# A change to a kernel

A Trainium2 kernel in Tile. Each change is traced through the code before it is run; then its result is given, and at the end why.

## The inputs

From the reference program:

~~~python
D_MODEL = 1024
BATCH = 1
SEQ = 512
DEPTH = 1
CHUNK = 64
LEFT_CHUNKS = 8
BAND = LEFT_CHUNKS + 1
N_HEADS = 16
HEAD_DIM = 64
D_ATTN = N_HEADS * HEAD_DIM
MAX_REL = 128
D_RNN = D_MODEL
N_RG_BLOCKS = 16
RG_BLOCK = D_RNN // N_RG_BLOCKS
CONV_W = 4
RG_C = 8.0
D_FF = ((8 * D_MODEL // 3 + 255) // 256) * 256
IN_COLS = 3 * D_ATTN + 2 * D_RNN + 2 * D_MODEL
EPS = 1e-6
NEG_INF = -1e30
kernel_name = "hybrid_chunked_attn_rglru_gated_block"
_drawn_inputs = setup_inputs
def setup_inputs(seed: int = 0) -> dict:
    key = jax.random.key(seed)
    ks = jax.random.split(key, 20)
    L = DEPTH
    def nrm(k, shape, fan_in):
        return jax.random.normal(k, shape, jnp.float32) * (fan_in ** -0.5)
    x = jax.random.normal(ks[0], (BATCH, SEQ, D_MODEL), jnp.float32)
    norm_mix_g = 1.0 + 0.05 * jax.random.normal(ks[1], (L, D_MODEL), jnp.float32)
    w_in = nrm(ks[2], (L, D_MODEL, IN_COLS), D_MODEL)
    b_merge = 0.01 * jax.random.normal(ks[3], (L, 2 * D_MODEL), jnp.float32)
    rel_table = 0.5 * jax.random.normal(ks[4], (L, N_HEADS, 2 * MAX_REL + 1), jnp.float32)
    w_attn_out = nrm(ks[5], (L, D_ATTN, D_MODEL), D_ATTN)
    conv_w = nrm(ks[6], (L, CONV_W, D_RNN), CONV_W)
    conv_b = 0.01 * jax.random.normal(ks[7], (L, D_RNN), jnp.float32)
    w_rg_r = nrm(ks[8], (L, N_RG_BLOCKS, RG_BLOCK, RG_BLOCK), RG_BLOCK)
    b_rg_r = 0.01 * jax.random.normal(ks[9], (L, D_RNN), jnp.float32)
    w_rg_i = nrm(ks[10], (L, N_RG_BLOCKS, RG_BLOCK, RG_BLOCK), RG_BLOCK)
    b_rg_i = 0.01 * jax.random.normal(ks[11], (L, D_RNN), jnp.float32)
    u = jax.random.uniform(ks[12], (L, D_RNN), jnp.float32, 0.9, 0.999)
    a0 = u ** (1.0 / RG_C)
    rg_lambda = jnp.log(a0) - jnp.log1p(-a0)
    w_rnn_out = nrm(ks[13], (L, D_RNN, D_MODEL), D_RNN)
    w_o = nrm(ks[14], (L, D_MODEL, D_MODEL), D_MODEL)
    norm_ffn_g = 1.0 + 0.05 * jax.random.normal(ks[15], (L, D_MODEL), jnp.float32)
    w_ffn_in = nrm(ks[16], (L, D_MODEL, 2 * D_FF), D_MODEL)
    w_ffn_out = nrm(ks[17], (L, D_FF, D_MODEL), D_FF)
    final_norm_g = 1.0 + 0.05 * jax.random.normal(ks[18], (D_MODEL,), jnp.float32)
    return {"x": x, "norm_mix_g": norm_mix_g, "w_in": w_in, "b_merge": b_merge,
            "rel_table": rel_table, "w_attn_out": w_attn_out, "conv_w": conv_w,
            "conv_b": conv_b, "w_rg_r": w_rg_r, "b_rg_r": b_rg_r, "w_rg_i": w_rg_i,
            "b_rg_i": b_rg_i, "rg_lambda": rg_lambda, "w_rnn_out": w_rnn_out, "w_o": w_o,
            "norm_ffn_g": norm_ffn_g, "w_ffn_in": w_ffn_in, "w_ffn_out": w_ffn_out,
            "final_norm_g": final_norm_g}
def setup_inputs(seed=0):
    import zlib
    import numpy as np
    out = dict(_drawn_inputs(seed))
    spreads = {}
    factors = {'norm_mix_g': 2.9,
     'b_merge': 25.827,
     'conv_b': 3.199,
     'b_rg_r': 38.212,
     'b_rg_i': 34.542,
     'norm_ffn_g': 4.39}
    for name, (base, spread) in spreads.items():
        noise = np.random.default_rng([zlib.crc32(name.encode()), seed]).standard_normal(out[name].shape)
        drawn = base * np.exp(spread * noise) if base else spread * noise
        out[name] = __import__('jax').numpy.asarray(drawn.astype(out[name].dtype))
    for name, factor in factors.items():
        out[name] = (out[name] * factor).astype(out[name].dtype)
    return out
~~~

## The kernel

This version passes the check below. Parts that the changes do not touch are left out, as marked.

~~~python
from contextlib import ExitStack
import concourse.bass as bass
import concourse.tile as tile
from concourse import mybir
from concourse._compat import with_exitstack
from concourse.masks import make_identity
F32 = mybir.dt.float32
F32R = mybir.dt.float32r
AF = mybir.ActivationFunctionType
ALU = mybir.AluOpType
PSUM = bass.MemoryType.PSUM
P = 128
D = 1024
S = 512
KT = D // P
NT = S // P
# ... lines 17 to 21 left out
EPS = 1e-6
# ... lines 23 to 25 left out
C_Q, C_K, C_V, C_XR, C_GR, C_GA, C_GB = (i * D for i in range(7))
# ... lines 27 to 36 left out
def block_kernel(ctx: ExitStack, tc: tile.TileContext, x, norm_mix_g, w_in, b_merge, rel_table,
# ... lines 38 to 41 left out
    def pool_of(name, bufs=1, side="left"):
        return tc.tile_pool(name=name, bufs=bufs, side=side, reuse_waits="tile")
    def opened(name, bufs=1, side="left"):
# ... lines 45 to 48 left out
    cp = ctx.enter_context(pool_of("cp"))
    cp.tile([P, 8], F32, name="cp_fill")
# ... lines 51 to 53 left out
    nm_stack, nm = opened("norm")
    rnn_stack, rnp = opened("rnn", 1, "right")
    qk_stack, qkp = opened("qk", 3, "right")
    z_stack, zp = opened("z", 1, "right")
    rw2_stack, rw2 = opened("rw2", 2, "right")
    ps = ctx.enter_context(tc.tile_pool(name="ps", bufs=2, space=PSUM))
# ... lines 60 to 88 left out
    def plan_qk(pr):
        plan(f"qk{pr}", cols(w_in, C_Q + pr * P, P), cols(w_in, C_K + pr * P, P))
# ... lines 91 to 129 left out
    whole, every = slice(0, CW), slice(0, S)
# ... lines 131 to 136 left out
        at = rows + k * P
        raw = out_raw_home(name) if name[:2] == "fo" else wp.tile([P, n, wide], F32, tag="raw", bufs=3, name=f"raw_{name}_{k}")
        to = 0
# ... lines 140 to 151 left out
        pl, bufs = (out_room[0], 2) if n % 5 in (2, 4) else (wp, 3)
# ... lines 153 to 155 left out
        pl, bufs = (wp, 4) if n % 7 in (1, 2, 3, 4) else (out_room[0], 3)
# ... lines 157 to 180 left out
    def out_add(kind, g, after=None):
        if after is not None:
            cell = cp.tile([P, NT], F32, tag="lsum", bufs=2, name=f"cell_{kind}_{g[0]}")
# ... lines 184 to 186 left out
        tc.keep_in_program_order(pool.dma_start(out=out_t[kind, g[0]][0][:], in_=what, accum_op=ALU.add, max_dma_last_dim=4096))
# ... lines 188 to 221 left out
        return lambda part, k, at=every: hl[:, part, k, at]
# ... lines 223 to 225 left out
        at = kh * S + u * CW
# ... lines 227 to 253 left out
    kept_sums = {(w, n): dr.tile([2, P, D], F32, name=f"{w}_t{n}") for w, n in (("o", 1), ("o", 2), ("f", 1), ("f", 2), ("f", 3))}
    kept_parts = {(w, n): dr.tile([2, P, 2 * D], F32, name=f"{w}_hl{n}") for w, n in (("o", 3), ("o", 4), ("f", 4))}
    def kept_block(dst, w, kh, half, u):
        at = kh * S + u * CW
        sp.dma_start(out=dst, in_={"o": w_o, "f": w_ffn_in}[w][at:at + CW, half * S:half * S + S].rearrange("(k p) e -> p k e", p=P))
    def sums_kept(pl, w, u):
# ... lines 260 to 270 left out
        for n, hi, lo in ((3, tiles[1], tiles[0]), (4, tiles[3], tiles[2])):
# ... lines 272 to 275 left out
            for part, o in enumerate((hi, lo)):
                sp.dma_start(out=kept_parts[w, n][u][:, part * D:(part + 1) * D], in_=f(o).rearrange("p k e -> p (k e)"))
    o_room = []
    def kept_weights(w, kind):
        if (w, kind) == ("f", "t4"):
            hl = [[sums_room.tile([P, 2, S], F32R, tag=f"t{1 + u}{part}", bufs=1, name=f"whl_f_t4_{u}{part}") for part in range(2)]
                  for u in range(2)]
            for u in range(2):
                for part in range(2):
                    ins = sp.dma_start(out=f(hl[u][part][:]).rearrange("p k e -> p (k e)"), in_=kept_parts[w, 4][u][:, part * D:(part + 1) * D])
# ... lines 286 to 288 left out
        pl, bufs = (o_room[0], 2) if w == "o" and kind in ("w11", "t2", "t4") else (wp, 4)
# ... lines 290 to 309 left out
        pl, bufs = (room[0], 1) if f_loads[0] % 4 == 0 and room else (wp, 3)
        raw = pl.tile([P, 2, S], F32, tag="raw", bufs=bufs, name=f"raw_{unit}_{kind}_{kh}{side}{u}")
        at, col = kh * S + u * CW, "gu".index(unit[1]) * DFF + int(unit[2]) * 2 * S + side * wide
        for to, n, of in (((0, 2 * P, P), (2 * P, P, 0)) if by_features(unit) and side else ((0, wide, 0),)):
# ... lines 314 to 382 left out
    def project(o, whl, c, xs, lo=0, hi=S):
        n = len(xs)
        for k in range(n):
            at = slice(c * P, (c + 1) * P)
            mm3(o[:, lo:hi], whl(0, k, at), whl(1, k, at),
                xs[k][:, 0, lo:hi], xs[k][:, 1, lo:hi], k == 0, k == n - 1)
    xt = [nm.tile([P, D], F32, name=f"x{t}") for t in range(NT)]
    for t in range(2):
        sp.dma_start(out=xt[t][:], in_=x[t * P:(t + 1) * P, :])
# ... lines 392 to 396 left out
    gm_r = nm.tile([8, P], F32, name="gm_r")
    act.dma_start(out=gm_r[:], in_=norm_mix_g.rearrange("(t p) -> t p", p=P))
    ident = cp.tile([P, P], F32, name="ident")
    make_identity(nc, ident[:])
    eps_t = cp.tile([P, 1], F32, name="eps_t")
    dve.memset(eps_t[:], EPS)
    warm = cp.tile([P, 1], F32, name="warm")
# ... lines 404 to 406 left out
    for t in range(2, NT):
        sp.dma_start(out=xt[t][:], in_=x[t * P:(t + 1) * P, :])
    load("gr0", 0)
    wrg_raw = nm.tile([P, 8, 2, 64], F32, name="wrg_raw")
# ... lines 411 to 414 left out
    vr = nm.tile([NV, P], F32, name="vr")
    pool.dma_start(out=vr[V_CW:V_CW + 32, :], in_=conv_w.rearrange("w (t p) -> (w t) p", p=P))
    for at, vec, n in ((V_CB, conv_b, 8), (V_BR, b_rg_r, 8), (V_LAM, rg_lambda, 8), (V_BM, b_merge, 16),
                       (V_GF, norm_ffn_g, 8)):
# ... lines 419 to 422 left out
    tab = nm.tile([HEADS, 2 * MAXREL + 1], F32, name="tab")
    act.dma_start(out=tab[:], in_=rel_table)
    def rstd(ssq, name):
        sd = cp.tile([P, 1], F32, tag="sd", bufs=4, name=f"sd_{name}")
        act.activation(sd[:], ssq, AF.Sqrt, bias=eps_t[:], scale=1.0 / D)
        rs = cp.tile([P, 1], F32, tag="rs", bufs=4, name=f"rs_{name}")
        dve.reciprocal(rs[:], sd[:])
        return rs
    def norm_half(pl, src, ssq, g, dst, half, name, whole_of, then=None, between=None, order=(0, 2, 4, 6), banks=None):
        xs = []
        for i in range(2):
            t = 2 * half + i
            rs = rstd(ssq[t], f"{name}{t}")
            xsc = pl.tile([P, D], F32, tag="xs", bufs=2, name=f"xs_{name}{t}")
            dve.tensor_scalar(xsc[:], src[t][:], rs[:, 0:1], None, ALU.mult)
            xs.append(xsc)
        if then:
            act.activation(warm[:], rs[:], then)
        for jp in order:
            if between:
                between(jp)
            pts = (banks(jp) if banks else
                   [ps.tile([P, 256], F32, tag=tag, bufs=2, name=f"pt_{name}{half}_{jp + j}") for j, tag in enumerate("ts")])
            pts = [pt[:, 0:256] for pt in pts]
            for i in range(2):
                for j in range(2):
                    pe.transpose(pts[j][:, i * P:(i + 1) * P], xs[i][:, (jp + j) * P:(jp + j + 1) * P], ident[:])
            parted = dst(jp, 0, half) is not None
            if parted:
                for j in range(2):
                    act.activation(dst(jp + j, 0, half), pts[j], AF.Identity, scale=g[:, jp + j:jp + j + 1])
                for j in range(2):
                    dve.scalar_tensor_tensor(dst(jp + j, 1, half), pts[j], g[:, jp + j:jp + j + 1],
                                             f(dst(jp + j, 0, half)), ALU.mult, ALU.subtract)
            for j in range(2):
                if parted:
                    pool.tensor_add(whole_of(jp + j, half), f(dst(jp + j, 0, half)), f(dst(jp + j, 1, half)))
                else:
                    act.activation(whole_of(jp + j, half), pts[j], AF.Identity, scale=g[:, jp + j:jp + j + 1])
    def features(pl, tag, name):
        t = pl.tile([P, KT, 2, S], F32R, tag=tag, name=name)
        return t, [t[:, k] for k in range(KT)]
    gm_p = ps.tile([P, S], F32, tag="s", bufs=2, name="gm_p")
    pe.transpose(gm_p[:, 0:8], gm_r[:], ident[0:8, 0:8])
    gm = cp.tile([P, 8], F32, name="gm")
    xn_all, xnT = features(xnp, "xn", "xnT")
    vc = cp.tile([P, NV], F32, name="vc")
    hb = cp.tile([P, 32], F32, name="hb")
    gf = vc[:, V_GF:V_GF + 8]
    def vectors():
        vp = ps.tile([P, S], F32, tag="t", bufs=2, name="vp")
        pe.transpose(vp[:, 0:NV], vr[:], ident[0:NV, 0:NV])
        dve.tensor_copy(vc[:], vp[:, 0:NV])
        pool.tensor_scalar(hb[:, 0:16], vc[:, V_BR:V_BR + 16], 0.5, None, ALU.mult)
        pool.tensor_scalar(hb[:, 16:32], vc[:, V_BM:V_BM + 16], 0.5, None, ALU.mult)
    def softplus_neg():
        lam = vc[:, V_LAM:V_LAM + 8]
        al = cp.tile([P, 8], F32, name="sp_al")
        act.activation(al[:], lam, AF.Abs)
        e = cp.tile([P, 8], F32, name="sp_e")
        act.activation(e[:], al[:], AF.Exp, scale=-1.0)
        e2 = cp.tile([P, 8], F32, name="sp_e2")
        dve.tensor_scalar(e2[:], e[:], 2.0, None, ALU.add)
        r = cp.tile([P, 8], F32, name="sp_r")
        dve.reciprocal(r[:], e2[:])
        s = cp.tile([P, 8], F32, name="sp_s")
        pool.tensor_mul(s[:], e[:], r[:])
        s2 = cp.tile([P, 8], F32, name="sp_s2")
        pool.tensor_mul(s2[:], s[:], s[:])
        poly = cp.tile([P, 8], F32, name="sp_p")
        pool.tensor_scalar(poly[:], s2[:], 1.0 / 17, 1.0 / 15, ALU.mult, ALU.add)
        for c in (13, 11, 9, 7, 5, 3):
            pool.tensor_mul(poly[:], poly[:], s2[:])
            pool.tensor_scalar(poly[:], poly[:], 1.0 / c, None, ALU.add)
        pool.tensor_mul(poly[:], poly[:], s2[:])
        pool.tensor_scalar(poly[:], poly[:], 1.0, None, ALU.add)
        pool.tensor_mul(poly[:], poly[:], s[:])
        neg = cp.tile([P, 8], F32, name="sp_n")
        pool.tensor_scalar(neg[:], lam, -1.0, 0.0, ALU.mult, ALU.max)
        pool.tensor_scalar(poly[:], poly[:], 2.0, None, ALU.mult)
        pool.tensor_add(neg[:], poly[:], neg[:])
        sp2 = cp.tile([P, 8], F32, name="sp2")
        pool.tensor_scalar(sp2[:], neg[:], 2.0, None, ALU.mult)
        sp4 = cp.tile([P, 8], F32, name="spm4")
        pool.tensor_scalar(sp4[:], neg[:], -4.0, None, ALU.mult)
        return sp2, sp4
# ... lines 509 to 529 stand in the diff
            act.activation(dst, src, AF.Copy, scale=rs[:, i:i + 1])
# ... lines 531 to 538 stand in the diff
            scaled_rows(half, 1, xs, rs, at)
        return xs, rs
    def scaled_rest(half, xs, rs):
        scaled_rows(half, 0, xs, rs, high)
        scaled_rows(half, 1, xs, rs, high, act)
    def turned(half, xs, jp):
        pts = [ps.tile([P, 256], F32, tag=tag, bufs=2, name=f"pt_mix{half}_{jp}{tag}") for tag in "ts"]
        for i in range(2):
            for j in range(2):
                pe.transpose(pts[j][:, i * P:(i + 1) * P], xs[i][:, (jp + j) * P:(jp + j + 1) * P], ident[:])
        for j in range(2):
            act.activation(part_of(jp + j, 0, half), pts[j][:], AF.Identity, scale=gm[:, jp + j:jp + j + 1])
        for j in range(2):
            dve.scalar_tensor_tensor(part_of(jp + j, 1, half), pts[j][:], gm[:, jp + j:jp + j + 1],
                                     f(part_of(jp + j, 0, half)), ALU.mult, ALU.subtract)
    def part_of(k, part, half):
        return xnT[k][:, part, half * 256:half * 256 + 256]
    def chunk_in_parts(name):
        tiles = [wp.tile([P, 2, 4, CW], F32R, tag="whl", bufs=4, name=f"whl_{name}_{k}") for k in (0, 4)]
        def part(k, n, eng):
            if (name, k - k % 4) not in raws:
                load(name, k - k % 4)
            at = slice(k % 4, k % 4 + n)
            hi, lo, src = tiles[k // 4][:, 0, at], tiles[k // 4][:, 1, at], raws[name, k - k % 4][:, at]
            act.activation(hi, src, AF.Copy)
            eng.tensor_sub(lo, src, f(hi))
            if at.stop == 4:
                raws.pop((name, k - k % 4))
        made.append(lambda part_, k, at: tiles[k // 4][:, part_, k % 4, at])
        return part
    first = {}
    def first_half(name, ks, tied=False):
        for c in range(2):
            if (name, c) not in first:
                first[name, c] = mm_tile(f"po_{name}_{c}")
        for k in ks:
            for c in range(2):
                at = slice(c * P, (c + 1) * P)
                whl = made[index[name]]
                mm3(first[name, c][:, 0:256], whl(0, k, at), whl(1, k, at),
                    xnT[k][:, 0, 0:256], xnT[k][:, 1, 0:256], k == 0, k == KT - 1, tied=tied)
    def first_pair(name, k0):
        for c in range(2):
            if (name, c) not in first:
                first[name, c] = mm_tile(f"po_{name}_{c}")
        for xp, kinds in ((0, (0, 1)), (1, (0,))):
            for k in (k0, k0 + 1):
                for wpart in kinds:
                    for c in range(2):
                        ins = pe.matmul(first[name, c][:, 0:256], made[index[name]](wpart, k, slice(c * P, (c + 1) * P)),
                                        xnT[k][:, xp, 0:256], start=k + xp + wpart == 0, stop=k + xp == KT)
                        tc.keep_in_program_order(ins)
    wrg = rw2.tile([P, 2, 8, P], F32R, bufs=1, name="wrg")
    def gate_weights():
        raw = wrg_raw[:].rearrange("p t a e -> p t (a e)")
        act.activation(wrg[:, 0], raw, AF.Copy)
        pool.tensor_sub(wrg[:, 1], raw, f(wrg[:, 0]))
    with tc.manual_schedule(engines={mybir.EngineType.Activation, mybir.EngineType.DVE, mybir.EngineType.Pool}):
        xs, rs = scaled_first(0)
        xr0 = chunk_in_parts("xr0")
        xr0(0, 2, dve)
        act.copy(gm[:], gm_p[:, 0:8])
        turned(0, xs, 0)
        first_pair("xr0", 0)
        scaled_rest(0, xs, rs)
        xr0(2, 2, dve)
        turned(0, xs, 2)
        first_pair("xr0", 2)
        xr0(4, 2, dve)
        turned(0, xs, 4)
        first_pair("xr0", 4)
        gr0 = chunk_in_parts("gr0")
        xr0(6, 2, dve)
        turned(0, xs, 6)
# ... lines 613 to 620 stand in the diff
        turned(1, xs, 0)
        first_half("gr0", range(7, 8), True)
        turned(1, xs, 2)
        vectors()
        sp2, spm4 = softplus_neg()
        turned(1, xs, 4)
        turned(1, xs, 6)
    ext = nm.tile([HEADS, 640], F32, tag="junk", bufs=1, name="ext")
    ext_d = dr.tile([HEADS, 640], F32, name="ext_d")
    pool.tensor_copy(ext[:, 0:384], tab[:, 256:257].to_broadcast([HEADS, 384]))
    pool.tensor_copy(ext[:, 384:640], tab[:, 255::-1])
    act.dma_start(out=ext_d[:], in_=ext[:])
    def bias_tile(h):
        b = aw.tile([P, S], F32, tag="bias", bufs=2, name=f"bias{h}")
        src = ext_d[h:h + 1, 0:S]
        band = bass.AP(tensor=src.tensor, offset=src.offset, ap=[[1, P], [1, S]])
        sp.dma_start(out=b[:], in_=band)
        pool.memset(b[64:128, 448:512], NEG)
        return b
    nm_stack.close()
    rw_stack, rw = opened("rw", 2)
    ob_stack, obp = opened("ob", 1)
    u_pairs = []
    def conv_in(j, po_xr):
        xc = rw.tile([P, S], F32, tag="xc", name=f"xc{j}")
        tap = vc[:, V_CW + 24 + j:V_CW + 25 + j]
        act.activation(xc[:], po_xr[:], AF.Identity, bias=vc[:, V_CB + j:V_CB + j + 1], scale=tap)
        return xc
    def conv_taps(j, po_xr, xc):
        for d in range(1, 4):
            at = V_CW + 8 * (3 - d) + j
            dve.scalar_tensor_tensor(xc[:, d:S], po_xr[:, 0:S - d], vc[:, at:at + 1], xc[:, d:S], ALU.mult, ALU.add)
    def conv_out(j, xc):
        xch = rw2.tile([P, 2, S], F32R, tag="xch", name=f"xch{j}")
        act.activation(xch[:, 0], xc[:], AF.Copy)
        pool.tensor_sub(xch[:, 1], xc[:], f(xch[:, 0]))
        return xch
    def rnn_conv(j, po_xr):
        xc = conv_in(j, po_xr)
        conv_taps(j, po_xr, xc)
        return xc, conv_out(j, xc)
    def gelu_in(j, po_gr):
        g = rw.tile([P, S], F32, tag="g", name=f"g{j}")
        act.activation(g[:], po_gr[:], AF.Square, scale=(GELU_C * GELU_A) ** 0.5)
        dve.scalar_tensor_tensor(g[:], g[:], GELU_C, po_gr[:], ALU.add, ALU.mult)
        return g
    def gelu_out(g, po_gr):
        act.activation(g[:], g[:], AF.Tanh)
        dve.scalar_tensor_tensor(g[:], g[:], 1.0, po_gr[:], ALU.add, ALU.mult)
    def rnn_gelu(j, po_gr):
        g = gelu_in(j, po_gr)
        gelu_out(g, po_gr)
        return g
    def rnn_gate_products(j, xch, tag):
        pos = [ps.tile([P, S], F32, tag=tag, bufs=4 if tag == "mm" else 2, name=f"rg{j}_{n}") for n in range(2)]
        for n, (wp_, xp) in enumerate(((0, 0), (1, 0), (0, 1))):
            for po, rows in zip(pos, (slice(0, HD), slice(HD, P))):
                ins = pe.matmul(po[:], wrg[rows, wp_, j], xch[rows, xp], start=n == 0, stop=n == 2)
                if j == n == 0:
                    tc.keep_in_program_order(ins)
        return pos
    def rnn_gates(j, xc, pos, g):
        gates = []
        for n in range(2):
            gt = rw.tile([P, S], F32, tag=f"gt{n}", bufs=(2, 3)[n], name=f"gt{j}_{n}")
            for blk, po in enumerate(pos):
                at = (blk + n) % 2 * HD
                act.activation(gt[blk * HD:blk * HD + HD], po[at:at + HD], AF.Tanh,
                               bias=hb[at:at + HD, 8 * n + j:8 * n + j + 1], scale=0.5)
            gates.append(gt)
        tr, ti = gates
        if j % 2 == 0:
            u_pairs.append(rw.tile([P, 2, S], F32, tag="u", bufs=2, name=f"u{j}"))
        u = u_pairs[-1][:, j % 2]
        act.activation(u, tr[:], AF.Tanh, bias=sp2[:, j:j + 1], scale=sp2[:, j:j + 1])
        act.activation(tr[:], tr[:], AF.Exp, bias=spm4[:, j:j + 1], scale=spm4[:, j:j + 1])
        dve.scalar_tensor_tensor(u, tr[:], 1.0, u, ALU.add, ALU.mult)
        a = rw.tile([P, S], F32, tag="a", bufs=3, name=f"a{j}")
        pool.tensor_scalar(a[:], u, -1.0, 1.0, ALU.mult, ALU.add)
        dve.scalar_tensor_tensor(u, u, 2.0, u, ALU.subtract, ALU.mult)
        dve.scalar_tensor_tensor(ti[:], ti[:], 1.0, xc[:], ALU.add, ALU.mult)
        return j, u, a, ti, g
    def rnn_scan(j, u, a, ti, g):
        dve.scalar_tensor_tensor(ti[:], ti[:], 0.5, u, ALU.mult, ALU.mult)
        dve.tensor_tensor_scan(u, a[:], ti[:], 0.0, ALU.mult, ALU.add)
        dve.scalar_tensor_tensor(u, u, 0.5, g[:], ALU.mult, ALU.mult)
# ... lines 707 to 781 left out
    def halves(e):
        own, other = slice(e * HD, e * HD + HD), slice(HD - e * HD, 2 * HD - e * HD)
        return own, other
    qk = {}
    def qk_pool(pr):
        return aw if pr % 2 else qkp
    def q_tile(pr):
        po = mm_tile(f"po_q{pr}")
        project(po, weights(f"qk{pr}"), 0, xnT)
        q = qk_pool(pr).tile([P, 2, S], F32R, tag="qk", bufs=1, name=f"q{pr}")
        for e in range(2):
# ... lines 793 to 795 left out
            dve.scalar_tensor_tensor(blocks(q[other, e]), src, 0.125, blocks(f(q[own, e])), ALU.mult, ALU.subtract)
        qk[pr] = [q]
    def k_tile(pr):
        po = mm_tile(f"po_k{pr}")
        project(po, weights(f"qk{pr}"), 1, xnT)
# ... lines 801 to 808 left out
        qk[pr].append(kk)
# ... lines 810 to 819 left out
    def x_sums():
# ... lines 821 to 832 left out
        add, sub = dve.tensor_add, dve.tensor_sub
        chain(s, (add, x_block(1, 0, 0), x_block(1, 1, 0)), (add, x_block(1, 0, 1)), (add, x_block(1, 1, 1)))
# ... lines 835 to 837 left out
        chain(s3, (sub, x_block(0, 0, 0), x_block(1, 0, 0)), (add, x_block(0, 0, 1)), (sub, x_block(1, 0, 1)))
        chain(s, (sub, x_block(0, 1, 0), s), (add, x_block(0, 1, 1)))
# ... lines 840 to 898 left out
    def scores(h):
        pr, e = divmod(h, 2)
        q, kk = qk[pr]
        bias = bias_tile(h)
        lsum = cp.tile([P, NT], F32, tag="lsum", bufs=2, name=f"l{h}")
        nmax = cp.tile([P, NT], F32, tag="nmax", bufs=2, name=f"m{h}")
        rl = cp.tile([P, NT], F32, tag="rl", bufs=2, name=f"rl{h}")
        prob = [aw2.tile([P, (qb + 1) * P], F32, tag=f"p{qb}", name=f"p{h}_{qb}") for qb in range(NT)]
        low = ps.tile([P, S], F32, tag="s", bufs=2, name=f"s{h}_01")
        scs = [low[:, 0:P], low[:, 256:512], mm_tile(f"s{h}_2"), ps.tile([P, S], F32, tag="s", bufs=2, name=f"s{h}_3")]
        def products(qb):
# ... lines 910 to 912 left out
            if qb == 0:
                pe.matmul(low[:, 0:2 * P], qs, kk[:, :, e, 0:P], start=True, stop=True, skip_group_check=True)
# ... lines 915 to 918 left out
        for qb in range(NT):
# ... lines 920 to 923 left out
            if qb == 0:
                dve.tensor_add(prob[0][:], low[:, 0:P], bias[:, S - P:S])
                src = low[:, P:2 * P]
            dve.tensor_tensor_reduce(prob[qb][:], src, prob[0][:] if qb == 0 else bias[:, S - w:S], -1.0, 3e38, ALU.add, ALU.min, nmax[:, qb:qb + 1])
            act.activation(prob[qb][:], prob[qb][:], AF.Exp, bias=nmax[:, qb:qb + 1], scale=-1.0, accum_out=lsum[:, qb:qb + 1])
        dve.reciprocal(rl[:], lsum[:])
        for qb in range(NT):
            eng = dve if qb == NT - 1 and h % 4 == 1 and h > 1 else pool
            eng.tensor_scalar(prob[qb][:], prob[qb][:], rl[:, qb:qb + 1], 1.0, ALU.mult, ALU.mult)
# ... lines 933 to 977 left out
    for j in range(KT):
# ... lines 979 to 984 left out
        dve.scalar_tensor_tensor(zB[j], zB[j], 1.0, po[:], ALU.add, ALU.mult)
# ... lines 986 to 1004 left out
    low_, high_ = slice(0, 256), slice(256, S)
    for j in range(KT):
        py = mm_tile(f"po_ya{j}")
        project(py, weights(f"ya{j - j % 2}", 2 if j >= 4 else 1), j % 2, aT)
        dve.scalar_tensor_tensor(ta[j], ta[j], 1.0, py[:], ALU.add, ALU.mult)
        dve.tensor_add(ta[j], ta[j], zB[j])
        at = low_ if j < 4 else every
# ... lines 1012 to 1030 left out
    ht = [hp.tile([P, D], F32, name=f"h{t}") for t in range(NT)]
# ... lines 1032 to 1043 left out
    q2 = [cp.tile([P, 2], F32, name=f"hsq2_{t}") for t in range(NT)]
    def o_product(banks, kind, rows, start):
        w = weights(f"o_{kind}", 2)
        src, kh, half = m_rows[rows]
        for a in range(2):
            toks = slice(half * 256 + a * P, half * 256 + (a + 1) * P)
# ... lines 1050 to 1052 left out
    def o_add(banks, half, cc, last=False):
        for a in range(2):
            t = 2 * half + a
            hs = ht[t][:, cc * S:(cc + 1) * S]
            ins = dve.scalar_tensor_tensor(hs, banks[a][:], 0.5, hs, ALU.mult, ALU.add)
            if half == a == cc == 0 and not last:
                tc.keep_in_program_order(ins)
            if last:
                junk = tg_.tile([P, S], F32, tag="tg", name=f"hj{t}_{cc}")
                act.activation(junk[:], hs, AF.Square, accum_out=q2[t][:, cc:cc + 1])
    def o_rows(half):
        for a in range(2):
            t = 2 * half + a
            q = cp.tile([P, 1], F32, tag="ssq", bufs=4, name=f"hsq{t}")
            dve.tensor_reduce(q[:], q2[t][:], mybir.AxisListType.X, ALU.add)
# ... lines 1068 to 1105 left out
    def f_product(banks, unit, kind, start, ahead=1, of=(0, 1), ks=range(4)):
# ... lines 1107 to 1109 left out
        for a in of:
            at = slice(a * P, (a + 1) * P)
            for k in ks:
                mm3(banks[a], src[:, 0, k, at], src[:, 1, k, at], w(0, k), w(1, k), start and k == 0, k == 3, parts=True)
    def f_product_by_features(banks, unit, kind, start, ahead=1):
# ... lines 1115 to 1117 left out
        for c in range(f_side(unit) // P):
            at = slice(c * P, (c + 1) * P)
# ... lines 1120 to 1134 left out
    def gated(unit, half, side, banks, keep=None):
# ... lines 1136 to 1223 left out
    for unit in f_units[1:]:
        n, last = int(unit[2]), unit == f_units[-1]
        product = f_product_by_features if by_features(unit) else f_product
        if by_features(unit) and unit[1] == "g":
            for i in range(8, FT // 2):
                act_tile(i)
            toks = (slice(0, 256), slice(256, S))
# ... lines 1231 to 1237 left out
        after = {"w11": x1[0][:, 0:1], "t1": z1[0][:, 0:1], "t2": x2[0][:, 0:1], "w22": x2[1][:, 0:1]}
# ... lines 1239 to 1270 left out
    osq = [cp.tile([P, 4], F32, name=f"osq{t}") for t in range(NT)]
# ... lines 1272 to 1294 left out
    def out_pair(o, t, i, w, start=False, at=every):
        for c in range(2):
            toks = slice(t * P, (t + 1) * P)
            mm3(o, actT[2 * i + c][0][:, toks], actT[2 * i + c][1][:, toks], w(0, c, at), w(1, c, at),
                start and c == 0, False, parts=True)
    def out_block(o, lhs, which, a, w, k, start, at=every):
        toks = slice(a * P, (a + 1) * P)
        mm3(o, lhs[:, which, 0, toks], lhs[:, which, 1, toks], w(0, k, at), w(1, k, at), start, False, parts=True)
    def h_add(cc, t, po, at=every, less=False):
        hs = ht[t][:, cc * S + at.start:cc * S + at.stop]
        (dve.tensor_sub if less else dve.tensor_add)(hs, *((hs, po) if less else (po, hs)))
    def h_sum(cc, t, po, i, at=every):
        hs = ht[t][:, cc * S + at.start:cc * S + at.stop]
        dve.tensor_add(hs, po, hs)
        junk = tg_.tile([P, S], F32, tag="tg", name=f"oj{t}_{i}")
        act.activation(junk[:, at], hs, AF.Square, accum_out=osq[t][:, i:i + 1])
    scaled = {}
    def h_scale(cc, t, at=every):
        if t not in scaled:
            scaled[t] = ohp[0].tile([P, D], F32, tag="act", bufs=PAIR_TILES, name=f"hg{t}")
        n = slice(cc * S + at.start, cc * S + at.stop)
        dve.tensor_mul(scaled[t][:, n], ht[t][:, n], g_fin[:, n])
    parts = {}
    def out_norm(t, i):
        part = cp.tile([P, 1], F32, tag="part", bufs=5, name=f"part{t}_{i}")
        dve.tensor_scalar(part[:], osq[t][:, i:i + 1], 1.0 / D, parts[t][:, 0:1] if i else EPS, ALU.mult, ALU.add)
        parts[t] = part
    def h_norm(t, i):
        o = scaled[t]
        sd = cp.tile([P, 1], F32, tag="sd", bufs=4, name=f"osd{t}")
        act.activation(sd[:], osq[t][:, i:i + 1], AF.Sqrt, bias=parts[t][:], scale=1.0 / D)
        rs = cp.tile([P, 1], F32, tag="rs", bufs=4, name=f"ors{t}")
        dve.reciprocal(rs[:], sd[:])
        act.activation(o[:, 0:384], o[:, 0:384], AF.Copy, scale=rs[:, 0:1])
        dve.tensor_scalar(o[:, 384:], o[:, 384:], rs[:, 0:1], None, ALU.mult)
# ... lines 1330 to 1336 left out
    with tc.manual_schedule(engines={mybir.EngineType.PE, mybir.EngineType.DVE, mybir.EngineType.Activation}):
# ... lines 1338 to 1417 left out
        if plain[:-2]:
            h_add(1, 3, po[3][:, CW:S], slice(CW, S))
# ... lines 1420 to 1422 left out
        g_fin = acp.tile([P, D], F32, tag="act", bufs=13, name="g_fin")
# ... lines 1424 to 1448 left out
    with tc.manual_schedule(engines={mybir.EngineType.PE, mybir.EngineType.DVE}):
        pieces = [*((t, every) for t in range(3)), (3, slice(0, CW)), (3, slice(CW, S))]
        last = bank("t", "po_last")
        for n, (t, at) in enumerate(pieces):
# ... lines 1453 to 1471 left out
def kernel(**inputs):
# ... lines 1473 to 1483 left out
    args.append(nc.dram_tensor("out_0_dram", (S, D), F32, kind="ExternalOutput").ap())
# ... lines 1485 to 1487 left out
    return r.results[0]["out_0_dram"].reshape(1, S, D)
~~~

## The check

Each version is built for the chip and then run in the instruction-level simulator with its race detector on. The run must end, and the outputs must be finite and agree with the reference within bounds. A version can fail by a data race, a semaphore race, a deadlock, NaN or inf, wrong values, a read of memory that it has not written, or a refusal by the build. The simulator fills memory that was never written with NaN and refuses most reads of bytes that still belong to an earlier tile. Tile gives a tile its slot at its first write; tiles of one tag take their slots in the order in which the code first writes them, while other ready work may be reordered; a deadlock over slots is found when the kernel is built.

## Change 1, to the kernel above

~~~diff
--- before.py
+++ after.py
@@ -509,21 +509,27 @@
     low, high = slice(0, S), slice(S, D)
     def junk_of(pl, tag, bufs, name):
         return pl.tile([P, D], F32, tag=tag, bufs=bufs, name=f"junk_{name}")
-    def rstds(half):
-        q = cp.tile([P, 4], F32, tag="ssq", bufs=4, name=f"ssq{half}")
-        sd = cp.tile([P, 2], F32, tag="sd", bufs=4, name=f"sd_mix{half}")
-        rs = cp.tile([P, 2], F32, tag="rs", bufs=4, name=f"rs_mix{half}")
-        a, b = xt[2 * half], xt[2 * half + 1]
+    def row_sums(half):
+        return (cp.tile([P, 4], F32, tag="ssq", bufs=4, name=f"ssq{half}"),
+                cp.tile([P, 2], F32, tag="sd", bufs=4, name=f"sd_mix{half}"),
+                cp.tile([P, 2], F32, tag="rs", bufs=4, name=f"rs_mix{half}"))
+    def first_sum(half, q, sd, rs):
+        a = xt[2 * half]
         junk = junk_of(nm, "junk", 1, f"a{half}")
         act.activation(junk[:], a[:], AF.Square, accum_out=q[:, 0:1])
         act.activation(sd[:, 0:1], q[:, 0:1], AF.Sqrt, bias=eps_t[:], scale=1.0 / D)
         dve.reciprocal(rs[:, 0:1], sd[:, 0:1])
+    def second_sum(half, q):
+        b = xt[2 * half + 1]
+        junk = junk_of(qkp, "qk", 1, f"c{half}")
+        dve.tensor_tensor_reduce(junk[:, high], b[:, high], b[:, high], 1.0 / D, EPS, ALU.mult, ALU.add, q[:, 2:3])
+    def root_of_second(half, q, sd):
+        b = xt[2 * half + 1]
         junk = junk_of(nm, "junk", 1, f"b{half}")
         act.activation(junk[:, low], b[:, low], AF.Square, accum_out=q[:, 1:2])
-        junk = junk_of(qkp, "qk", 1, f"c{half}")
-        dve.tensor_tensor_reduce(junk[:, high], b[:, high], b[:, high], 1.0 / D, EPS, ALU.mult, ALU.add, q[:, 2:3])
         act.activation(sd[:, 1:2], q[:, 1:2], AF.Sqrt, bias=q[:, 2:3], scale=1.0 / D)
-        return sd, rs
+    def scaled_tiles(half):
+        return [nm.tile([P, D], F32, tag="xs", bufs=2, name=f"xs_mix{2 * half + i}") for i in range(2)]
     def scaled_rows(half, i, xs, rs, at, eng=None):
         dst, src = xs[i][:, at], xt[2 * half + i][:, at]
         if eng is act:
@@ -531,8 +537,11 @@
         else:
             dve.tensor_scalar(dst, src, rs[:, i:i + 1], None, ALU.mult)
     def scaled_first(half):
-        xs = [nm.tile([P, D], F32, tag="xs", bufs=2, name=f"xs_mix{2 * half + i}") for i in range(2)]
-        sd, rs = rstds(half)
+        xs = scaled_tiles(half)
+        q, sd, rs = row_sums(half)
+        first_sum(half, q, sd, rs)
+        root_of_second(half, q, sd)
+        second_sum(half, q)
         scaled_rows(half, 0, xs, rs, low)
         dve.reciprocal(rs[:, 1:2], sd[:, 1:2])
         for at in (slice(0, 256), slice(256, S)):
@@ -613,8 +622,16 @@
         first_pair("xr0", 6)
         gr0(0, 4, dve)
         first_half("gr0", range(0, 4))
+        q, sd, rs = row_sums(1)
+        xs = scaled_tiles(1)
+        first_sum(1, q, sd, rs)
+        second_sum(1, q)
+        scaled_rows(1, 0, xs, rs, low)
         gr0(4, 4, dve)
-        xs, rs = scaled_first(1)
+        root_of_second(1, q, sd)
+        dve.reciprocal(rs[:, 1:2], sd[:, 1:2])
+        for at in (slice(0, 256), slice(256, S)):
+            scaled_rows(1, 1, xs, rs, at)
         gate_weights()
         first_half("gr0", range(4, 7))
         scaled_rest(1, xs, rs)
~~~

### Trace

1. The hunks in order.
 - Hunk 1 removes `rstds` and splits it in four. `row_sums` makes the cp tiles ssq [P,4], sd [P,2] and rs [P,2], each tag with 4 buffers. `first_sum` takes the root for row tile a. `second_sum` is the DVE half-row reduce into `q[:, 2:3]`. `root_of_second` is the Square into `q[:, 1:2]` plus the Sqrt into `sd[:, 1:2]`. `scaled_tiles` makes the two `xs` tiles.
 - Hunk 2: `scaled_first` calls the pieces in the order first_sum, root_of_second, second_sum.
 - Hunk 3: for half 1 the call of `scaled_first(1)` is written out inline, with `gr0(4, 4, dve)` moved between the first row's scaling and `root_of_second`.
 - No PSUM bank and no semaphore is named in the diff.

2. Tile creation. `row_sums` returns q, sd, rs in that order, and both call sites unpack `q, sd, rs`. Shapes, tags and buffer counts equal the removed lines. `scaled_tiles` repeats the removed list with `2 * half + i`. Tile gives slots at first write, so making xs before or after q changes nothing. Space does not grow: no tag or size is new. This closes on the new lines themselves.

3. `first_sum`, half 0: a = xt[0]. ACT squares a with `accum_out=q[:, 0:1]`, and ACT roots `q[:, 0:1]` into `sd[:, 0:1]` with bias `eps_t`. DVE takes the reciprocal into `rs[:, 0:1]`. Every operand has an earlier writer: `eps_t` by `dve.memset(eps_t[:], EPS)` and `q[:, 0:1]` by the Square just above. The first-row chain is sound.

4. The split of the second row. Who writes `q[:, 2:3]`, and who reads it? The writer is `dve.tensor_tensor_reduce(junk[:, high], ..., 1.0 / D, EPS, ALU.mult, ALU.add, q[:, 2:3])` in `second_sum`. The reader is `act.activation(sd[:, 1:2], q[:, 1:2], AF.Sqrt, bias=q[:, 2:3], scale=1.0 / D)` in `root_of_second`. In the removed `rstds` the reduce stood above this Sqrt. The order now depends on the caller.

5. Half 0 by hand, in `scaled_first(0)`, which the manual schedule calls first:
 - `first_sum(0, q, sd, rs)` writes q column 0, sd column 0 and rs column 0.
 - `root_of_second(0, q, sd)` has ACT write q column 1 over 512 elements of xt[1]; then ACT reads q columns 1 and 2 and writes sd column 1.
 - `second_sum(0, q)` has DVE write q column 2.

 At the Sqrt, columns 0 and 1 of `ssq0` are written. Column 2 has no writer yet anywhere in the code above it.

6. Could the dependency tracking still put the reduce before the Sqrt? Tile follows RAW, WAR and WAW in the order in which instructions are traced. The Sqrt is traced first as a read of `q[:, 2:3]`, with no earlier write of that column to wait on. The later reduce is a write after that read, so it waits for the Sqrt. The block is also under `tc.manual_schedule` for Activation, DVE and Pool. The order is therefore fixed against the needed one: the reduce cannot overtake the Sqrt, and the read takes bytes without this tile's data on every schedule. The engines are not racing, because the order is enforced in the wrong direction.

7. What do those bytes hold? `ssq0` is the first printed tile of tag "ssq" in cp; the other printed use, `hsq{t}`, comes far later. No printed line writes column 2 of this slot earlier, and a write to column 0 or 1 does not fill it. An fp32 tile has 4 bytes per column, so the bias reads bytes 8 to 11 of the slot's row. The simulator holds NaN in memory never written. An ACTIVATE computes func(scale * in + bias), so a NaN bias gives a NaN result: the Trainium skill's page "ScalarE: Activation LUTs" states that affine and that special inputs go to per-function results. If the read were let through, `sd[:, 1:2]` would carry the damage into `dve.reciprocal(rs[:, 1:2], sd[:, 1:2])`, and all scaled values of xt[1] would be bad.

8. The Square inside `root_of_second`: its junk is nm tag "junk" with one buffer, taken after junk a0. Both writers are ACT and no one reads junk, so the release of a0 follows its own Square. In half 0 the qkp tag "qk" junk is written on `[:, high]` alone, by DVE, and is never read. Neither blocks.

9. Half 1, hunk 3. The order is first_sum, second_sum, scaled_rows of row 0, `gr0(4, 4, dve)`, then `root_of_second(1, q, sd)`. Here the DVE reduce writes `q[:, 2:3]` before the Sqrt reads it, so the bias is this half's own value plus EPS. Column 1 is written by the Square directly above the Sqrt. The half 0 defect does not repeat.

10. xs slots in half 1. Tag xs has 2 buffers, both held by half 0. The first write of half 1 is `scaled_rows(1, 0, xs, rs, low)`. The last readers of half 0 are the transposes in `turned(0, xs, 6)`, placed earlier. The name `xs` is rebound after that call, so the old list is not needed again, and `scaled_rest(1, xs, rs)` and `turned(1, xs, ...)` use the new list. Row 0 takes slot one and row 1 slot two, in code order. No slot cycle appears.

11. Is there a wait cycle from the moved `gr0(4, 4, dve)`? ACT order: Square a1, Sqrt, gr0 Copy, Square b1, Sqrt. DVE order: reciprocal, reduce, row 0 scaling, gr0 subtraction, reciprocal, row 1 scaling. DVE's subtraction needs ACT's Copy, which stands ahead of ACT's second Sqrt. That Sqrt needs DVE's reduce, which stands ahead of the subtraction. All edges point forward. `first_half("gr0", range(4, 7))` still follows the chunk's conversion.

12. Row 1 in half 1 is scaled in slices 0:256 and 256:512. That is columns 0 to 511, the same range as in `scaled_first`; `scaled_rest` takes `high`, 512 to 1023. Coverage is complete for both rows, row 0 by `low` and `high`.

13. Weighing. Half 1 is consistent. Half 0 reads `q[:, 2:3]` in the Sqrt before `second_sum` writes it, on every schedule, near the start of the run. The first fault to be met is the read of a column never written. NaN in sd, rs and the outputs would be its consequence if the read were not itself reported. The forecast is a failure by an unwritten read, with NaN the nearest alternative.

Verdict before the run: it reads memory that it has not written, or goes out of bounds (chance of passing: 3 in 100).

### Result

The version read memory that it had not written, or went out of bounds.

~~~text
RuntimeError: Attempt to read data for sbuf tensor ssq0_187 (id: 28) accessed memory that's uninitialized
~~~

## Trying a fix

Steps 4 and 5 already find this fault: `ssq0_187` is the tile `ssq0` of half 0, and its column 2 is read by the Sqrt in `root_of_second` before `second_sum` writes it. A repair must trace the reduce first; swapping the two calls in `scaled_first` matches the order half 1 already has.

~~~diff
--- before.py
+++ after.py
@@ -541,6 +541,6 @@
         q, sd, rs = row_sums(half)
         first_sum(half, q, sd, rs)
+        second_sum(half, q)
         root_of_second(half, q, sd)
-        second_sum(half, q)
         scaled_rows(half, 0, xs, rs, low)
         dve.reciprocal(rs[:, 1:2], sd[:, 1:2])
~~~

With the calls swapped, the reduce writes `q[:, 2:3]` before the Sqrt takes it as bias, so all three columns read in half 0 have a writer. On DVE the reduce still follows the first reciprocal, and on ACT the order of Squares and Sqrts is unchanged. No tile or byte is added. Half 1 already has this order, and its moved `gr0(4, 4, dve)` forms no cycle in the printed order. What remains is a fault in half 1 that the early stop hid. Chance of passing: 93 in 100.

The patched version passed the check.

The run confirms that `ssq0` column 2 is now written before it is read. It also shows that the early stop hid no fault in half 1 that the check can find. The hunks passed together, so none is proven alone, and the patched version was not run on a chip. The swap cures the fault and gives up no part of the split: the Sqrt has to follow the reduce, and ACT's Square can still run beside it. The printed lines show no other place to mend, since half 1 already calls `second_sum` first.

## Why change 1 failed

The deciding rule is that a read needs its write earlier in the code. It comes from the code and from dependency tracking in code order, which orders accesses as written and cannot supply a missing value. Before the change, one function body, `rstds`, kept the reduce above the Sqrt for both halves.

A chip would be harmed too (not run): the ScalarE page gives the result as func(scale * in + bias), so stale SBUF bytes would enter the root and mis-scale `xt[1]`.

The trace in hindsight. The forecast was right. Step 5 decided it by walking the three calls for half 0, and step 6 showed that dependency tracking fixes the wrong order rather than repairing it.

Step 7 rested on left-out lines for earlier users of the slot; the message settles that the bytes were unwritten.

The patched version keeps hunk 3's inline order for half 1, which supports steps 9 to 12 in the simulator.

To carry over. When one function is split into helpers, check at each call site that every column a helper reads, a bias operand included, is written by code that stands earlier, in another helper or outside them; one call site may be right and another wrong.
